# A change to a kernel

A Trainium2 kernel in raw Bass. Each change is traced through the code before it is run; then its result is given, and at the end why.

## The inputs

From the reference program:

~~~python
D_MODEL = 1024
BATCH = 1
SEQ = 512
DEPTH = 2
A_WIDTH = 512
A_GROUPS = 8
A_CHUNK = 128
B_HEADS = 8
B_NOPE = 64
B_ROPE = 32
B_VDIM = 64
B_QK = B_NOPE + B_ROPE
B_Q_LORA = 384
B_KV_LORA = 256
Q_BLOCK = 128
ROPE_BASE = 10000.0
C_HEADS = 8
C_DK = 64
C_DV = 64
C_CONV = 4
C_CHUNK = 64
C_QKV = C_HEADS * (2 * C_DK + C_DV)
C_Z = C_HEADS * C_DV
N_BRANCH = 3
BRANCH_WIDTH = 512
D_FF = 4 * D_MODEL
EPS = 1e-6
SPLIT_SIZES = (A_WIDTH, A_WIDTH, B_Q_LORA, B_KV_LORA, B_ROPE, C_QKV, C_Z, C_HEADS, C_HEADS, N_BRANCH * D_MODEL)
D_IN = 2 * A_WIDTH + B_Q_LORA + B_KV_LORA + B_ROPE + C_QKV + C_Z + 2 * C_HEADS + N_BRANCH * D_MODEL
kernel_name = "hybrid_gated_gmlp_mla_deltanet"
_drawn_inputs = setup_inputs
def setup_inputs(seed: int = 0) -> dict:
    key = jax.random.key(seed)
    ks = jax.random.split(key, 24)
    f32 = jnp.float32
    def nrm(k, shape, scale):
        return jax.random.normal(k, shape, f32) * scale
    def gain(k, shape):
        return 1.0 + 0.02 * jax.random.normal(k, shape, f32)
    x = jax.random.normal(ks[0], (BATCH, SEQ, D_MODEL), f32)
    offset = jax.random.randint(ks[1], (BATCH, 1), 0, 4096, dtype=jnp.int32)
    positions = offset + jnp.arange(SEQ, dtype=jnp.int32)[None, :]
    dt = jnp.exp(jax.random.uniform(ks[15], (DEPTH, C_HEADS), f32) * (jnp.log(0.1) - jnp.log(0.001)) + jnp.log(0.001))
    return {
        "x": x,
        "positions": positions,
        "norm1_g": gain(ks[2], (DEPTH, D_MODEL)),
        "w_in": nrm(ks[3], (DEPTH, D_MODEL, D_IN), D_MODEL ** -0.5),
        "sgu_norm_g": gain(ks[4], (DEPTH, A_WIDTH)),
        "w_spatial": nrm(ks[5], (DEPTH, A_GROUPS, A_CHUNK, A_CHUNK), A_CHUNK ** -0.5),
        "b_spatial": gain(ks[6], (DEPTH, A_GROUPS, A_CHUNK)),
        "q_lat_norm_g": gain(ks[7], (DEPTH, B_Q_LORA)),
        "w_q_up": nrm(ks[8], (DEPTH, B_Q_LORA, B_HEADS * B_QK), B_Q_LORA ** -0.5),
        "kv_lat_norm_g": gain(ks[9], (DEPTH, B_KV_LORA)),
        "w_kv_up": nrm(ks[10], (DEPTH, B_KV_LORA, B_HEADS * (B_NOPE + B_VDIM)), B_KV_LORA ** -0.5),
        "q_norm_g": gain(ks[11], (DEPTH, B_QK)),
        "k_norm_g": gain(ks[12], (DEPTH, B_QK)),
        "conv_w": nrm(ks[13], (DEPTH, C_CONV, C_QKV), C_CONV ** -0.5),
        "a_log": jnp.log(jax.random.uniform(ks[14], (DEPTH, C_HEADS), f32, 1.0, 16.0)),
        "dt_bias": dt + jnp.log(-jnp.expm1(-dt)),
        "o_norm_g": gain(ks[16], (DEPTH, C_DV)),
        "w_branch": nrm(ks[17], (DEPTH, N_BRANCH, BRANCH_WIDTH, D_MODEL), BRANCH_WIDTH ** -0.5),
        "w_out": nrm(ks[18], (DEPTH, D_MODEL, D_MODEL), D_MODEL ** -0.5),
        "norm2_g": gain(ks[19], (DEPTH, D_MODEL)),
        "w_ff1": nrm(ks[20], (DEPTH, D_MODEL, D_FF), D_MODEL ** -0.5),
        "w_ff2": nrm(ks[21], (DEPTH, D_FF, D_MODEL), D_FF ** -0.5),
    }
def setup_inputs(seed=0):
    import zlib
    import numpy as np
    out = dict(_drawn_inputs(seed))
    spreads = {}
    factors = {'norm1_g': 2.69,
     'sgu_norm_g': 8.0,
     'b_spatial': 6.48,
     'q_lat_norm_g': 8.0,
     'kv_lat_norm_g': 8.0,
     'q_norm_g': 8.0,
     'k_norm_g': 8.0,
     'o_norm_g': 6.561}
    for name, (base, spread) in spreads.items():
        noise = np.random.default_rng([zlib.crc32(name.encode()), seed]).standard_normal(out[name].shape)
        drawn = base * np.exp(spread * noise) if base else spread * noise
        out[name] = __import__('jax').numpy.asarray(drawn.astype(out[name].dtype))
    for name, factor in factors.items():
        out[name] = (out[name] * factor).astype(out[name].dtype)
    return out
~~~

## The kernel

This version passes the check below. Parts that the changes do not touch are left out, as marked.

~~~python
from contextlib import ExitStack
import numpy as np
import concourse.bass as bass
from concourse import mybir
F32 = mybir.dt.float32
F32R = mybir.dt.float32r
I32 = mybir.dt.int32
BF16 = mybir.dt.bfloat16
ALU = mybir.AluOpType
ACT = mybir.ActivationFunctionType
AX = mybir.AxisListType
P = 128
DEPTH = 2
SEQ = 512
D = 1024
TT = SEQ // P
KD = D // P
A_WIDTH, A_GROUPS = 512, 8
HEADS = 8
PAIRS = HEADS // 2
NOPE, ROPE, VDIM = 64, 32, 64
QK = NOPE + ROPE
Q_LORA, KV_LORA = 384, 256
CHUNK, CDIM = 64, 64
# ... lines 25 to 28 left out
ROPE_BASE = 10000.0
# ... lines 30 to 37 left out
C_B = C_Z + 512
# ... lines 39 to 45 stand in the diff
    + [("lat", j) for j in range(5)] + [("z", j) for j in range(4)] + [("av", j) for j in range(3)]
# ... lines 47 to 69 left out
RAW, RING = 2, 4
FF0 = UNIT_NO[("ff1", 0)]
assert U % RING == 0 and FF0 % RING == 0
CST = {}
# ... lines 74 to 76 left out
    CST[_name] = (_at, _at + _n)
    _at += _n
NCST = _at
NCST_F32 = CST["pair"][0]
LOW, STACK = 32, 32 + HEADS
PRM = {}
# ... lines 83 to 85 left out
    PRM[_name] = (_at, _at + _n)
    _at += _n
NPRM = _at
ROUND = 1.5 * 2.0 ** 23
TWO_PI = (6.28125, 8117 * 2.0 ** -22, 2 * np.pi - 6.28125 - 8117 * 2.0 ** -22)
ROPE_STEPS = 16
class Steps:
    def __init__(self):
        self.n = 0
    def next(self):
        self.n += 1
        return self.n
# ... lines 98 to 121 left out
def hybrid_trunk(nc, stream, params, x, positions, constants, out):
    with ExitStack() as ctx:
        def sb(name, shape, dt=F32):
            return ctx.enter_context(nc.sbuf_tensor(name, shape, dt))
        def sem(name):
            return ctx.enter_context(nc.semaphore(name))
        hHi, hLo = sb("hHi", [P, KD, SEQ], F32R), sb("hLo", [P, KD, SEQ], F32R)
        wraw = sb("wraw", [P, RAW, UCOLS])
        wHi, wLo = sb("wHi", [P, RING, UCOLS], F32R), sb("wLo", [P, RING, UCOLS], F32R)
        cst, prm = sb("cst", [P, NCST_F32]), sb("prm", [P, NPRM])
        identr, inclr = sb("identr", [P, P], F32R), sb("inclr", [P, CHUNK], F32R)
        identb, causalb = sb("identb", [P, P], BF16), sb("causalb", [P, P], BF16)
        headr, pairr = sb("headr", [P, HEADS, P], F32R), sb("pairr", [P, 2, PAIRS, P], F32R)
        posi, posf = sb("posi", [P, TT], I32), sb("posf", [P, TT])
        trig = sb("trig", [P, 2, TT, ROPE // 2])
        epsb, epsb64, lnscale = sb("epsb", [P, 1]), sb("epsb64", [P, 1]), sb("lnscale", [P, 1])
# ... lines 138 to 143 stand in the diff
        rowmax, negmax = sb("rowmax", [P, 2]), sb("negmax", [P, 2])
        psums, pinv = sb("psums", [P, 2, HEADS]), sb("pinv", [P, 2, HEADS])
# ... lines 146 to 151 left out
        selin = at(32, "selin", [STACK, (PAIRS + HEADS) * P])
# ... lines 153 to 156 left out
        sg, gy = at(96, "sg", tile2), at(100, "gy", tile2)
# ... lines 158 to 160 left out
        gtok, gone = at(68, "gtok", [P, TT, STACK]), at(69, "gone", [P, 2, TT, HEADS])
        lnkq, abc, late = at(70, "lnkq", [P, 2, TT, HEADS]), at(71, "abc", [P, 3, TT, HEADS]), at(75, "late", [P, TT, HEADS])
        absplit = at(72, "absplit", [P, 3, TT, STACK], F32R)
        xrow, arow, krT = at(88, "xrow", [P, SEQ]), at(90, "arow", [P, SEQ]), at(92, "krT", [ROPE, SEQ])
        bsplit, rowsr = at(64, "bsplit", [STACK, SEQ], F32R), at(66, "rowsr", [P, TT, 2, CHUNK], F32R)
# ... lines 166 to 184 left out
        biasr = at(88, "biasr", [STACK, P], F32R)
# ... lines 186 to 190 left out
        def c(name, i=0, n=None, parts=P):
            a, b = CST[name]
            return cst[0:parts, a + i * (n or 0):(a + (i + 1) * n if n else b)]
        def p(name, i=None, parts=P):
            a, b = PRM[name]
# ... lines 196 to 202 stand in the diff
        unit_high = sem("unit_high")
        split_begun = sem("split_begun")
        unit_split, unit_done = sem("unit_split"), sem("unit_done")
        x_stored, prm_loaded, x_loaded = sem("x_stored"), sem("prm_loaded"), sem("x_loaded")
        h_lo, x_copied, sq_ready = sem("h_lo"), sem("x_copied"), sem("sq_ready")
        acc_step, stat_summed, rl_done, rstd_ready = sem("acc_step"), sem("stat_summed"), sem("rl_done"), sem("rstd_ready")
# ... lines 209 to 249 left out
        vector_step, scalar_step = sem("vector_step"), sem("scalar_step")
        bank_read = [sem(f"bank_read{bank}") for bank in range(2)]
        per = PerLayer
# ... lines 253 to 260 left out
        def _(sp):
            def load_unit(n, slot):
                sp.dma_start(wraw[:, slot], stream[bass.ds(n, 1)].rearrange("a p n -> p (a n)")
                             ).then_inc(raw_loaded[slot], 16)
# ... lines 265 to 272 stand in the diff
                    sp.wait_ge(unit_split, n + slot - RAW + 1)
                    load_unit(n + slot, slot)
        @block.gpsimd
        def _(pool):
            def split(slot, loads, done_before):
                raw = slot % RAW
                pool.wait_ge(raw_loaded[raw], 16 * loads)
                pool.sem_inc(split_begun, 1)
                nc.gpsimd.tensor_scalar(wHi[:, slot], wraw[:, raw], 1.0, 0.0, ALU.mult, ALU.add).then_inc(unit_high, 1)
                pool.wait_ge(unit_high, done_before + 1)
                nc.gpsimd.tensor_tensor(wLo[:, slot], wraw[:, raw], wHi[:, slot].bitcast(F32),
                                        ALU.subtract).then_inc(unit_split, 1)
            for slot in range(RING):
                split(slot, slot // RAW + 1, slot)
            with pool.Fori(1, DEPTH * U // RING) as turn:
                n = turn * RING
                for slot in range(RING):
                    pool.wait_ge(unit_done, n + slot - RING + 1)
# ... lines 291 to 297 stand in the diff
                    return ps[:, 2 + n]
# ... lines 299 to 303 left out
                def turn_x():
                    for d in range(KD):
# ... lines 306 to 312 left out
                            last = nc.tensor.transpose(sums_bank(d)[:, t * P:(t + 1) * P], xin[:, t, d * P:(d + 1) * P], ident)
# ... lines 314 to 319 stand in the diff
                    slot = unit % RING
                    pe.wait_ge(unit_split, layer * per.unit_split + done)
                    for dd in range(4):
# ... lines 323 to 331 left out
                        for i in range(2):
                            k, w = 2 * kk + i, i * 512 + dd * P
                            last = passes(sums_bank(d), (wHi, wLo), np.s_[:, slot, w:w + P], (fHi[b], fLo[b]), np.s_[:, k], k == 0, k == 7)
# ... lines 335 to 344 left out
                def project(tile, steps=range(KD)):
                    n, u = TILE_NO[tile], UNIT_NO[tile]
                    if steps[0] == 0:
                        if n >= 2:
                            pe.wait_ge(bank_read[n % 2], layer * per.bank_read + n // 2)
                        pe.wait_ge(unit_split, layer * per.unit_split + u + 1)
                    slot = u % RING
                    for k in steps:
                        if n == 0:
                            pe.wait_ge(h_lo, layer * per.h_lo + k + 1)
                        last = passes(bank_of(n), (wHi, wLo), np.s_[:, slot, k * P:(k + 1) * P], (hHi, hLo), np.s_[:, k], k == 0, k == KD - 1)
                    if steps[-1] == KD - 1:
                        last.then_inc(unit_done, 1)
# ... lines 358 to 370 left out
                def cumulate():
                    pe.wait_ge(g_token, layer * per.g_token + 1)
                    pe.wait_ge(tri_done, 1)
# ... lines 374 to 412 left out
                def prep(tt):
# ... lines 414 to 420 left out
                    pair = 2 + 2 * (tt % 2)
# ... lines 422 to 443 left out
                def lower_products():
                    pe.wait_ge(inv_placed, layer * per.inv_placed + 1)
                    pe.wait_ge(linv_ready, layer * per.linv_ready + 2)
                    pe.wait_ge(kr_copied, layer * per.kr_copied + 1)
                    for hf in range(2):
                        for ch in range(2):
                            for n in range(16):
                                g = 16 * hf + n
                                tt, h = divmod(g, HEADS)
                                last = mm(S(2 + 2 * hf + ch)[64 * ch + 32:64 * ch + 64, 32 * n:32 * n + 32],
                                          gated[64 * ch:64 * ch + 32, tt, 0, h, 32:64], upper[64 * ch:64 * ch + 32, g], start=True, stop=True)
                            last.then_inc(lower_done, 1)
                def corner_products():
                    pe.wait_ge(inv_placed, layer * per.inv_placed + 3)
                    for hf in range(2):
                        for ch in range(2):
                            pe.wait_ge(lower_copied, layer * per.lower_copied + 2 * hf + ch + 1)
                            for n in range(16):
                                g = 16 * hf + n
                                tt, h = divmod(g, HEADS)
                                last = mm(S(2 * hf + ch)[64 * ch:64 * ch + 32, 32 * n:32 * n + 32],
                                          lower[64 * ch + 32:64 * ch + 64, g], gated[64 * ch + 32:64 * ch + 64, tt, 0, h, 32:64], start=True, stop=True)
                            last.then_inc(corner_done, 1)
# ... lines 467 to 502 left out
                def branch_out(br, first, beside=None):
                    for d2 in range(4):
# ... lines 505 to 511 left out
                        slot = u % RING
# ... lines 513 to 531 left out
                for i in range(12):
                    if i or layer:
                        project((("k", "q", "v")[i // 4], i % 4))
# ... lines 535 to 542 left out
                    if i == 9:
                        turn_rows()
                        pe.wait_ge(consts_done, 1)
# ... lines 546 to 548 left out
                for j in range(5):
# ... lines 550 to 569 stand in the diff
                        turn_delta_output(m // 2 - 2)
                project(("av", 2))
# ... lines 572 to 574 left out
                for n in range(2):
                    u = UNIT_NO[("kvup", n)]
                    slot = u % RING
                    pe.wait_ge(unit_split, layer * per.unit_split + u + 1)
                    for t in range(TT):
# ... lines 580 to 582 left out
                        for k in range(2):
                            last = passes(S(g % 4), (latHi, latLo), np.s_[:, 3 + k, t * P:(t + 1) * P],
# ... lines 585 to 590 left out
                for n in range(2):
                    u = UNIT_NO[("qup", 2 * n)]
                    slot = u % RING
# ... lines 594 to 633 left out
                def weigh_pair(pair):
                    i, j = pair // 4, pair % 4
                    pe.wait_ge(pT_copied, layer * per.pT_copied + 2 * pair + 2)
# ... lines 637 to 708 left out
                for q in range(4):
                    b = q % 2
                    for f in range(8):
                        n, slot = 8 * q + f, f % RING
# ... lines 713 to 724 left out
                    norm = 2 * layer + 2 if q == 3 and layer < DEPTH - 1 else None
                    for half in range(2):
                        for kk in range(4):
# ... lines 728 to 732 left out
                            if half and q == 3 and layer == DEPTH - 1:
                                turn_out(kk)
                if layer == DEPTH - 1:
                    for d in range(4, KD):
# ... lines 737 to 746 stand in the diff
                    act.wait_ge(h_lo, 8 * norm + d + 1)
                    nc.scalar.activation(sums_bank(d) if d else acc[:], sums_bank(d), ACT.Square).then_inc(sq_ready, 1)
                if norm % 2 == 0:
                    act.wait_ge(prm_loaded, 16 * (norm // 2 + 1))
# ... lines 751 to 757 left out
            def stream_root(norm):
                act.wait_ge(stat_summed, norm + 1)
                nc.scalar.activation(rl[:], ps[:, 4], ACT.Ln, bias=epsb[:], scale=1.0 / D).then_inc(rl_done, 1)
                act.wait_ge(rl_done, norm + 1)
                nc.scalar.activation(rstdT[:], rl[:], ACT.Exp, scale=-0.5).then_inc(rstd_ready, 1)
            def store_stream(norm):
                act.wait_ge(x_copied, 8 * norm + 8)
                act.dma_start(out.rearrange("(p a) d -> p (a d)", p=P), xT[:].rearrange("p k s -> p (k s)")).then_inc(x_stored, 16)
# ... lines 766 to 772 stand in the diff
                nc.scalar.copy(pairr[rows, ch].rearrange("p j n -> p (j n)"), selin[:, 0:PAIRS * P])
                nc.scalar.copy(headr[rows, :, 64 * ch:64 * ch + 64], selin[:, PAIRS * P:].rearrange("p (h n) -> p h n", h=HEADS)[:, :, 0:64])
                nc.scalar.copy(inclr[64 * ch:64 * ch + 64], c("incl")[64 * ch:64 * ch + 64, 64 * ch:64 * ch + 64])
# ... lines 776 to 783 stand in the diff
                def S(n):
                    return ps[:, 2 + n]
                def inverse_root(o, i, scale):
                    f(o, i, ACT.Ln, bias=epsb[0:o.shape[0]], scale=scale).then_inc(scalar_step, 1)
                    act.wait_ge(scalar_step, steps.next())
# ... lines 789 to 818 left out
                def chunk_exps(m):
# ... lines 820 to 823 left out
                    act.wait_ge(qk_bcast, layer * per.qk_bcast + m + 1)
# ... lines 825 to 836 stand in the diff
                        f(lnkq[:, 1], sums[:, 1], ACT.Ln, bias=epsb64[:], scale=float(CDIM)).then_inc(ln_done, 1)
                        act.wait_ge(cum_done, layer * per.cum_done + 1)
# ... lines 839 to 844 stand in the diff
                act.wait_ge(c_turned, layer * per.c_turned + 1)
                for ch in range(2):
                    ins = nc.scalar.copy(rowsr[64 * ch:64 * ch + STACK, :, 1],
                                         S(4)[0:STACK].rearrange("p (t c s) -> p t c s", t=TT, c=2)[:, :, ch])
                ins.then_inc(c_rows, 1)
                act.wait_ge(b_turned, layer * per.b_turned + 1)
                nc.scalar.copy(bsplit[:], S(5)[0:STACK]).then_inc(bsplit_ready, 1)
# ... lines 852 to 864 left out
                def take_z(j):
                    n = TILE_NO[("z", j)]
                    act.wait_ge(z_scaled, layer * per.z_scaled + j + 1)
                    f(szz[:, j], bank_of(n), ACT.Silu).then_inc(bank_read[n % 2], 1)
                    if j == 3:
                        act.wait_ge(bank_read[n % 2], layer * per.bank_read + n // 2 + 1)
                        act.sem_inc(z_ready, 4)
# ... lines 872 to 877 stand in the diff
                    square_lat(j)
# ... lines 879 to 882 left out
                f(linv[:, 1], S(3), ACT.Ln, bias=epsb[:], scale=1.0 / KV_LORA).then_inc(lln_done, 1)
# ... lines 884 to 890 stand in the diff
                        act.wait_ge(lower_done, layer * per.lower_done + 2 * hf + ch + 1)
# ... lines 892 to 904 stand in the diff
                        act.wait_ge(osum_ready, layer * per.osum_ready + tt - 1)
# ... lines 906 to 911 left out
                for m in range(CHUNKS):
                    tt, ch = divmod(m, 2)
                    hs = np.s_[64 * ch:64 * ch + 64]
# ... lines 915 to 923 left out
                early, final = np.s_[:, :, 0:3 * P], np.s_[:, :, 3 * P:]
# ... lines 925 to 933 left out
                def heads_scale(n, order):
                    act.wait_ge(qkss_ready, layer * per.qkss_ready + order + 1)
# ... lines 936 to 941 stand in the diff
                        if t == TT - 1:
# ... lines 943 to 964 left out
                            f(avT[:, j], avT[:, j], ACT.Gelu).then_inc(av_ready, 1)
# ... lines 966 to 971 stand in the diff
                        f(khT[0:QK, 2 * m:2 * m + 2], ps[0:QK, 2 + 2 * (m % 2):4 + 2 * (m % 2)], ACT.Copy, scale=p("kgt", 0, QK)).then_inc(qk_copied_a, 1)
# ... lines 973 to 1023 left out
                for j in range(4):
# ... lines 1025 to 1030 stand in the diff
                    act.wait_ge(h_lo, (layer + 1) * per.h_lo)
                    act.dma_start(prm[:], params[layer + 1]).then_inc(prm_loaded, 16)
# ... lines 1033 to 1038 left out
                if layer < DEPTH - 1:
# ... lines 1040 to 1042 left out
                else:
                    for d in range(KD):
                        act.wait_ge(out_turned, d + 1)
                        nc.scalar.copy(ost[:, :, d * P:(d + 1) * P], bank_of(d).rearrange("p (t n) -> p t n", t=TT)).then_inc(ost_copied, 1)
                        if d in (3, 5, 7):
                            act.wait_ge(ost_copied, d + 1)
                            cols = np.s_[(0 if d == 3 else (d - 1) * P):(d + 1) * P]
                            act.dma_start(out[:, cols].rearrange("(t p) d -> p t d", p=P), ost[:, :, cols]).then_inc(out_stored, 16)
            act.wait_ge(x_stored, 16 * DEPTH)
            act.wait_ge(prm_loaded, 16 * DEPTH)
# ... lines 1053 to 1067 stand in the diff
                else:
                    dve.wait_ge(unit_done, done + d // 4 * 4 + 4)
            def stream_low(norm, full, done):
# ... lines 1071 to 1074 left out
                def accumulate(d):
# ... lines 1076 to 1078 left out
                    nc.vector.tensor_tensor(acc[:], acc[:], sums_bank(d), ALU.add).then_inc(acc_step, 1)
                if norm % 2 == 0:
                    dve.wait_ge(prm_loaded, 16 * (norm // 2 + 1))
                for d in range(KD):
                    if norm:
                        sums_ready(d, full, done)
                        nc.vector.tensor_tensor(sums_bank(d), sums_bank(d), xT[:, d], ALU.add).then_inc(x_added, 1)
# ... lines 1086 to 1088 left out
                        accumulate(d - 2)
# ... lines 1090 to 1119 stand in the diff
                    return ps[:, 2 + n]
                def scaled(o, tile):
                    dve.wait_ge(unit_done, layer * per.unit_done + UNIT_NO[tile] + 1)
                    return tt_(o, bank_of(TILE_NO[tile]), rstdT[:], ALU.mult)
                def take(o, tile):
                    scaled(o, tile).then_inc(bank_read[TILE_NO[tile] % 2], 1)
                def branch_merge(br, first, after=None, finished=None):
                    gate = sg if first else sg2
                    for d in range(KD):
# ... lines 1129 to 1135 left out
                        dst = merged[:, d] if first == 0 else gy[:, d % 2]
# ... lines 1137 to 1140 left out
                        if first:
                            dve.wait_ge(y_read, layer * per.y_read + 8 * first + d + 1)
                            ins = tt_(merged[:, d], merged[:, d], gy[:, d % 2], ALU.add)
# ... lines 1144 to 1149 left out
                            finished(d)
# ... lines 1151 to 1173 stand in the diff
                    src, dst = bank_of(TILE_NO[(name, j)]), convd[:, i % 2]
                    scaled(src, (name, j)).then_inc(vector_step, 1)
                    dve.wait_ge(vector_step, steps.next())
                    if i >= 2:
                        dve.wait_ge(act_tile, layer * per.act_tile + i - 1)
                    ts_(dst, src, p("conv", w0 + 3), None, ALU.mult).then_inc(vector_step, 1)
                    dve.wait_ge(vector_step, steps.next())
                    for back in range(1, CONV):
                        ins = stt(dst[:, back:], src[:, 0:SEQ - back], p("conv", w0 + 3 - back), dst[:, back:], ALU.mult, ALU.add)
                        if back < CONV - 1:
                            ins.then_inc(vector_step, 1)
                            dve.wait_ge(vector_step, steps.next())
# ... lines 1186 to 1199 left out
                for i in range(9):
                    conv(i)
                    if i == 0:
                        stt(arow[0:STACK], xrow[0:STACK], -1.0, xrow[0:STACK], ALU.mult, ALU.max).then_inc(soft_abs, 1)
                    if i == 2:
                        dve.wait_ge(soft_ln, layer * per.soft_ln + 1)
                        ts_(slope[0:HEADS], expa[:], -1.0, None, ALU.mult)
# ... lines 1207 to 1212 stand in the diff
                        nc.vector.tensor_copy(gtok[:], turned)
                        for ch in range(2):
                            rows = np.s_[64 * ch:64 * ch + 64]
                            ins = nc.vector.tensor_copy(gone[rows, ch], turned[rows, :, 0:HEADS])
# ... lines 1217 to 1219 left out
                stt(abc[:, 2], lnkq[:, 0], -0.5, gsum, ALU.mult, ALU.subtract)
                stt(abc[:, 1], lnkq[:, 1], -0.5, gsum, ALU.mult, ALU.add)
                stt(abc[:, 0], lnkq[:, 0], -0.5, gsum, ALU.mult, ALU.add).then_inc(vector_step, 1)
                dve.wait_ge(vector_step, steps.next())
                tt_(late[:], abc[:, 2], glast, ALU.add).then_inc(weights_done, 1)
                tt_(abc[:, 0], abc[:, 0], gtok[:, :, LOW:STACK], ALU.add).then_inc(vector_step, 1)
                dve.wait_ge(vector_step, steps.next())
                nc.vector.tensor_copy(absplit[:, :, :, 0:HEADS], abc[:]).then_inc(vector_step, 1)
                dve.wait_ge(vector_step, steps.next())
                tt_(absplit[:, :, :, LOW:STACK], abc[:], absplit[:, :, :, 0:HEADS].bitcast(F32), ALU.subtract).then_inc(rows_split, 1)
# ... lines 1230 to 1256 left out
                for g in range(4):
                    rows = np.s_[32 * g:32 * g + 32]
# ... lines 1259 to 1269 left out
                for k in range(31):
                    part = outer[:, 0:(k + 1) * (31 - k)].rearrange("p (j i) -> p j i", j=k + 1)
                    tt_(part, xt[:, 0:k + 1, k:k + 1].broadcast_to([P, k + 1, 31 - k]),
                        lanes[:, k:k + 1, k + 1:].broadcast_to([P, k + 1, 31 - k]), ALU.mult).then_inc(inv_step, 1)
                    dve.wait_ge(inv_step, layer * per.inv_step + 2 * k + 1)
                    tt_(xt[:, 0:k + 1, k + 1:], xt[:, 0:k + 1, k + 1:], part, ALU.subtract).then_inc(inv_step, 1)
# ... lines 1276 to 1287 left out
                for g in (0, 2):
                    rows = np.s_[32 * g:32 * g + 32]
# ... lines 1290 to 1292 left out
                for g in (1, 3, 0, 2):
                    rows = np.s_[32 * g:32 * g + 32]
# ... lines 1295 to 1303 left out
                def scale_o(tt):
                    dve.wait_ge(oinv_ready, layer * per.oinv_ready + tt + 1)
                    tt_(by_head(o_tm[:, tt]), by_head(o_tm[:, tt]), ostat[:, tt].unsqueeze(2).broadcast_to([P, HEADS, 64]), ALU.mult).then_inc(on_done, 1)
                def gate_o(tt):
                    dve.wait_ge(o_token_turned, layer * per.o_token_turned + tt + 1)
                    ts = np.s_[:, :, tt * P:(tt + 1) * P]
                    stt(oval[ts], S(4 + tt % 2).rearrange("p (j n) -> p j n", j=PAIRS), p("onorm", 0), szz[ts], ALU.mult, ALU.mult).then_inc(oval_ready, 1)
                def split_o(part, done):
                    dve.wait_ge(b_hi, layer * per.b_hi + done)
                    tt_(bLo[part], oval[part], bHi[part].bitcast(F32), ALU.subtract).then_inc(b_lo, 1)
                dve.wait_ge(z_ready, layer * per.z_ready + 4)
                dve.wait_ge(state_zero, layer * per.state_zero + 1)
                for m in range(CHUNKS):
# ... lines 1317 to 1322 left out
                    tt_(sdec[:], state[:], eglb[:, :, m:m + 1].broadcast_to([P, PAIRS, P]), ALU.mult).then_inc(sdec_done, 1)
# ... lines 1324 to 1329 left out
                    tt_(state[64:128, :, 64:128], sdec[64:128, :, 64:128], upd[64:128, :, 64:128], ALU.add).then_inc(state_done, 1)
# ... lines 1331 to 1344 left out
                def latent(d):
                    if d < 5:
# ... lines 1347 to 1350 left out
                        stt(ltmp[:, d % 2], latT[:, d], g, linv[:, 0 if d < 3 else 1], ALU.mult, ALU.mult).then_inc(lat_val, 1)
# ... lines 1352 to 1359 left out
                nc.vector.tensor_copy(ktm[:, :, :, NOPE:], krope[:].unsqueeze(2).broadcast_to([P, TT, HEADS, ROPE])).then_inc(kr_placed, 1)
# ... lines 1361 to 1364 left out
                def rotate_heads(n):
# ... lines 1366 to 1380 left out
                    tt_(x2, rtmp[:, 1], other, ALU.add).then_inc(qk_ready, 1)
                ropes = S(5).rearrange("p (n i t r) -> p n i t r", n=2, i=4, t=TT)
                dve.wait_ge(trig_done, 1)
# ... lines 1384 to 1391 left out
                tt_(heads(ktm), heads(ktm), headstat[:, 1].unsqueeze(2).broadcast_to([P, TT * HEADS, QK]), ALU.mult).then_inc(qk_scaled, 1)
# ... lines 1393 to 1444 left out
                invert_sums(3)
# ... lines 1446 to 1451 stand in the diff
                dve.wait_ge(vector_step, steps.next())
                nc.vector.tensor_copy(biasr[0:HEADS], p("bsp", parts=HEADS)).then_inc(vector_step, 1)
                dve.wait_ge(vector_step, steps.next())
                tt_(biasr[LOW:LOW + HEADS], p("bsp", parts=HEADS), biasr[0:HEADS].bitcast(F32), ALU.subtract)
                dve.wait_ge(ainv_ready, layer * per.ainv_ready + 1)
                for j in range(4):
                    stt(avT[:, j], avT[:, j], p("sgu", j), ainv[:], ALU.mult, ALU.mult).then_inc(av_scaled, 1)
# ... lines 1459 to 1476 left out
                for q in range(4):
                    for n in range(8):
# ... lines 1479 to 1485 left out
                        stt(relu[:, n % 2], bank_of(n), 0.0, rstdT[:], ALU.max, ALU.mult).then_inc(relu_done, 1)
                        dve.wait_ge(relu_done, layer * per.relu_done + seen + 1)
                        tt_(bank_of(n), relu[:, n % 2], relu[:, n % 2], ALU.mult).then_inc(fsq_step, 1)
# ... lines 1489 to 1494 stand in the diff
                    else:
                        for d in range(KD):
                            sums_ready(d, full, done)
                            tt_(xT[:, d], xT[:, d], sums_bank(d), ALU.add).then_inc(x_added, 1)
def shape_constants():
    t = np.zeros((P, NCST), np.float32)
    def put(name, a):
        a = np.asarray(a, np.float32)
        t[:a.shape[0], CST[name][0]:CST[name][0] + a.reshape(a.shape[0], -1).shape[1]] = a.reshape(a.shape[0], -1)
# ... lines 1504 to 1506 left out
    put("incl", np.where(same & (i <= m), 0.0, NEG))
# ... lines 1508 to 1522 left out
    freq = (np.float32(1) / (np.float32(ROPE_BASE) ** (np.arange(half, dtype=np.float32) / np.float32(half)))).astype(np.float32)
# ... lines 1524 to 1601 left out
~~~

## The check

Each version is built for the chip and then run in the instruction-level simulator with its race detector on. The run must end, and the outputs must be finite and agree with the reference within bounds. A version can fail by a data race, a semaphore race, a deadlock, NaN or inf, wrong values, a read of memory that it has not written, or a refusal by the build. The simulator fills memory that was never written with NaN and refuses most reads of bytes that still belong to an earlier tile.

## Change 1, to the kernel above

~~~diff
--- before.py
+++ after.py
@@ -39,7 +39,7 @@
 C_A = C_B + HEADS
 GATES = C_A + HEADS
 D_IN = GATES + 3 * D
-MISC_ROPE, MISC_B, MISC_A = 0, 32, 64
+MISC_A, MISC_B, MISC_ROPE = 0, 32, 64
 TILES = (
     [("misc", 0)]
     + [("k", j) for j in range(4)] + [("q", j) for j in range(4)] + [("v", j) for j in range(4)]
@@ -138,6 +138,7 @@
         rstdT = sb("rstdT", [P, SEQ])
         token = sb("token", [P, 2, TT, HEADS])
         eglb, expa = sb("eglb", [P, PAIRS, CHUNKS]), sb("expa", [HEADS, 1])
+        sgn = sb("sgn", [STACK, 1])
         slope, tri = sb("slope", [STACK, 1]), sb("tri", [P, P])
         ostat = sb("ostat", [P, TT, HEADS])
         headstat = sb("headstat", [P, 2, TT * HEADS])
@@ -196,7 +197,7 @@
             return prm[0:parts, a:b] if i is None else prm[0:parts, a + i:a + i + 1]
         ident = c("ident")
         const_zero, tri_done = sem("const_zero"), sem("tri_done")
-        consts_in, sel_in, pos_in, consts_done = sem("consts_in"), sem("sel_in"), sem("pos_in"), sem("consts_done")
+        ident_in, tables_in, consts_done = sem("ident_in"), sem("tables_in"), sem("consts_done")
         x_in, x_turned = [sem(f"x{part}_in") for part in range(4)], sem("x_turned")
         rope_step, trig_done = sem("rope_step"), sem("trig_done")
         raw_loaded = [sem(f"raw{slot}_loaded") for slot in range(RAW)]
@@ -265,8 +266,12 @@
             for part in range(4):
                 cols = np.s_[part * 256:(part + 1) * 256]
                 sp.dma_start(xin[:, :, cols], x[:, cols].rearrange("(t p) d -> p t d", p=P)).then_inc(x_in[part], 16)
-            for slot in range(RAW):
-                load_unit(slot, slot)
+                if part % 2:
+                    load_unit(part // 2, part // 2)
+            sp.dma_start(cst[:, P:], constants[:, P:NCST_F32]).then_inc(tables_in, 16)
+            sp.dma_start(posi[:], positions).then_inc(tables_in, 16)
+            sp.dma_start(selin[:], constants[0:STACK, CST["pair"][0]:CST["sel"][1]]).then_inc(tables_in, 16)
+            sp.dma_start(prm[:, PRM["bsp"][0]:], params[0][:, PRM["bsp"][0]:]).then_inc(tables_in, 16)
             with sp.Fori(1, DEPTH * U // RAW) as turn:
                 n = turn * RAW
                 for slot in range(RAW):
@@ -291,7 +296,7 @@
                     split(slot, turn * (RING // RAW) + (slot // RAW + 1), n + slot)
         @block.tensor
         def _(pe):
-            pe.wait_ge(consts_in, 16)
+            pe.wait_ge(ident_in, 16)
             for layer in range(DEPTH):
                 mm = nc.tensor.matmul
                 def S(n):
@@ -314,6 +319,7 @@
                         last.then_inc(x_turned, 1)
                 def sum_stream(norm):
                     pe.wait_ge(acc_step, 7 * norm + 7)
+                    pe.wait_ge(tables_in, 64)
                     mm(S(2), c("ones"), acc[:], start=True, stop=True).then_inc(stat_summed, 1)
                 def wide_sums(d2s, b, unit, done, norm):
                     half, kk = d2s
@@ -550,20 +556,20 @@
                     project(("lat", j))
                     if j < 4:
                         prep(j)
+                project(("z", 0))
                 pe.wait_ge(tok_scaled, layer * per.tok_scaled + 8)
                 for t in range(TT):
                     last = nc.tensor.transpose(S(4)[:, t * ROPE:(t + 1) * ROPE], krT[:, t * P:(t + 1) * P], c("ident", parts=ROPE)[:, 0:ROPE])
                 last.then_inc(kr_turned, 1)
-                project(("z", 0))
                 for j in range(5):
                     pe.wait_ge(lsq_ready, layer * per.lsq_ready + j + 1)
                     last = mm(S(2 if j < 3 else 3), c("ones"), lsq[:, j % 2], start=j in (0, 3), stop=j in (2, 4))
                     last.then_inc(lsq_step, 1)
                 project(("z", 1))
+                lower_products()
                 project(("z", 2))
-                lower_products()
+                corner_products()
                 project(("z", 3))
-                corner_products()
                 for m in range(CHUNKS):
                     recur(m)
                     if m in (4, 6):
@@ -737,10 +743,11 @@
                         turn_out(d)
         @block.scalar
         def _(act):
-            act.dma_start(cst[:], constants[:, 0:NCST_F32]).then_inc(consts_in, 16)
-            act.dma_start(prm[:], params[0]).then_inc(prm_loaded, 16)
-            act.dma_start(posi[:], positions).then_inc(pos_in, 16)
-            act.dma_start(selin[:], constants[0:STACK, CST["pair"][0]:CST["sel"][1]]).then_inc(sel_in, 16)
+            def roots_and_exponents():
+                nc.scalar.preload_act_table_set("natural_log_exp_and_others")
+            act.dma_start(cst[:, 0:P], constants[:, 0:P]).then_inc(ident_in, 16)
+            act.dma_start(prm[:, 0:PRM["bsp"][0]], params[0][:, 0:PRM["bsp"][0]]).then_inc(prm_loaded, 16)
+            roots_and_exponents()
             def stream_high(norm, ready, count):
                 gain = "g2" if norm % 2 else "g1"
                 def square(d):
@@ -766,7 +773,7 @@
             stream_high(0, x_turned, 0)
             store_stream(0)
             stream_root(0)
-            act.wait_ge(sel_in, 16)
+            act.wait_ge(tables_in, 64)
             act.wait_ge(const_zero, 1)
             for ch in range(2):
                 rows = np.s_[64 * ch:64 * ch + STACK]
@@ -776,8 +783,6 @@
             nc.scalar.copy(identr[:], ident)
             nc.scalar.copy(identb[:], ident)
             nc.scalar.copy(causalb[:], c("causal")).then_inc(consts_done, 1)
-            act.wait_ge(rope_step, ROPE_STEPS)
-            nc.scalar.activation(trig[:], trig[:], ACT.Sin).then_inc(trig_done, 1)
             steps = Steps()
             for layer in range(DEPTH):
                 f = nc.scalar.activation
@@ -825,12 +830,14 @@
                     f(S(2 + m % 2), S(2 + m % 2), ACT.Exp).then_inc(qk_exp, 1)
                 for i in range(9):
                     if i == 1:
+                        roots_and_exponents()
                         act.wait_ge(soft_abs, layer * per.soft_abs + 1)
                         f(arow[0:STACK], arow[0:STACK], ACT.Exp, scale=-1.0).then_inc(scalar_step, 1)
                         act.wait_ge(scalar_step, steps.next())
                         f(expa[:], p("alog", parts=HEADS), ACT.Exp)
                         f(arow[0:STACK], arow[0:STACK], ACT.Ln, bias=1.0).then_inc(soft_ln, 1)
                     if i == 8:
+                        roots_and_exponents()
                         act.wait_ge(csq_summed, layer * per.csq_summed + 8)
                         sums = S(0)[:, 0:2 * TT * HEADS].rearrange("p (a t h) -> p a t h", a=2, t=TT)
                         f(lnkq[:, 0], sums[:, 0], ACT.Ln, bias=epsb[:])
@@ -839,6 +846,9 @@
                         f(eglb[:].rearrange("p j (t c) -> p c t j", c=2), S(1)[:, 256:288].rearrange("p (c t j) -> p c t j", c=2, t=TT),
                           ACT.Exp).then_inc(egl_done, 1)
                     take_conv(i)
+                    if i == 7 and layer == 0:
+                        act.wait_ge(rope_step, ROPE_STEPS)
+                        nc.scalar.activation(trig[:], trig[:], ACT.Sin).then_inc(trig_done, 1)
                 act.wait_ge(weights_done, layer * per.weights_done + 1)
                 f(token[:, 0], late[:], ACT.Exp)
                 f(token[:, 1], gtok[:, :, LOW:STACK], ACT.Exp).then_inc(token_done, 1)
@@ -872,6 +882,7 @@
                 act.wait_ge(act_tile, layer * per.act_tile + 12)
                 square_lat(0)
                 square_lat(1)
+                roots_and_exponents()
                 act.wait_ge(kr_turned, layer * per.kr_turned + 1)
                 nc.scalar.copy(krope[:], S(4)[:, 0:TT * ROPE].rearrange("p (t r) -> p t r", t=TT)).then_inc(kr_copied, 1)
                 for j in range(2, 5):
@@ -884,7 +895,7 @@
                 for n in range(2):
                     act.wait_ge(lln_done, layer * per.lln_done + n + 1)
                     f(linv[:, n], linv[:, n], ACT.Exp, scale=-0.5).then_inc(linv_ready, 1)
-                for j in range(3):
+                for j in range(2):
                     take_z(j)
                 for hf in range(2):
                     for ch in range(2):
@@ -892,13 +903,15 @@
                         rows = np.s_[64 * ch + 32:64 * ch + 64]
                         f(lower[rows, 16 * hf:16 * hf + 16].rearrange("p n s -> p (n s)"), S(2 + 2 * hf + ch)[rows], ACT.Copy, scale=-1.0
                           ).then_inc(lower_copied, 1)
-                take_z(3)
+                take_z(2)
                 for hf in range(2):
                     for ch in range(2):
                         rows = np.s_[64 * ch:64 * ch + 32]
                         act.wait_ge(corner_done, layer * per.corner_done + 2 * hf + ch + 1)
                         nc.scalar.copy(gated[rows, 2 * hf:2 * hf + 2, 0, :, 32:64],
                                        S(2 * hf + ch)[rows].rearrange("p (t h s) -> p t h s", t=2, h=HEADS)).then_inc(corner_placed, 1)
+                take_z(3)
+                roots_and_exponents()
                 def square_o(tt):
                     act.wait_ge(o_copied, layer * per.o_copied + 2 * tt + 2)
                     if tt >= 2:
@@ -936,6 +949,7 @@
                     f(headstat[:, n], headstat[:, n], ACT.Ln, bias=epsb[:], scale=1.0 / QK).then_inc(scalar_step, 1)
                     act.wait_ge(scalar_step, steps.next())
                     f(headstat[:, n], headstat[:, n], ACT.Exp, scale=-0.5, bias=lnscale[:] if n == 0 else 0.0).then_inc(qkr_ready, 1)
+                roots_and_exponents()
                 act.wait_ge(y_read, layer * per.y_read + 8)
                 for n in range(2):
                     for t in range(TT):
@@ -966,6 +980,7 @@
                 act.wait_ge(up_copied, layer * per.up_copied + 16)
                 act.wait_ge(qkss_ready, layer * per.qkss_ready + 1)
                 f(qksq[:], qtm[:], ACT.Square).then_inc(qksq_ready, 1)
+                roots_and_exponents()
                 for m in range(5):
                     act.wait_ge(qk_turned, layer * per.qk_turned + m + 1)
                     if m < 4:
@@ -1025,6 +1040,7 @@
                     act.wait_ge(bval_ready, layer * per.bval_ready + j + 1)
                     nc.scalar.copy(bHi[:, j], aval[:, j]).then_inc(b_hi, 1)
                 branch_gates(0, 2)
+                roots_and_exponents()
                 stream_high(2 * layer + 1, x_added, layer * per.x_added)
                 stream_root(2 * layer + 1)
                 if layer < DEPTH - 1:
@@ -1053,15 +1069,15 @@
             act.wait_ge(out_stored, 48)
         @block.vector
         def _(dve):
-            turns = Steps()
+            turns, steps = Steps(), Steps()
             nc.vector.memset(headr[:].bitcast(F32), 0.0)
             nc.vector.memset(pairr[:].bitcast(F32), 0.0).then_inc(const_zero, 1)
             nc.vector.memset(slope[:], -1.0)
+            nc.vector.memset(sgn[LOW:], -1.0)
+            nc.vector.memset(sgn[0:LOW], 1.0)
             nc.vector.memset(epsb[:], EPS)
             nc.vector.memset(epsb64[:], CDIM * EPS)
             nc.vector.memset(lnscale[:], float(np.log(QK ** -0.5)))
-            dve.wait_ge(consts_in, 16)
-            nc.vector.tensor_scalar(tri[:], c("incl"), -1.0, None, ALU.is_ge).then_inc(tri_done, 1)
             def sums_ready(d, full, done):
                 if d % 4 < 3:
                     dve.wait_ge(sums_full, full + d // 4 * 3 + d % 4 + 1)
@@ -1090,30 +1106,38 @@
                 low(KD - 1)
                 accumulate(KD - 2)
                 accumulate(KD - 1)
+            def zero_rows():
+                nc.vector.memset(rowsr[:].bitcast(F32), 0.0)
+                nc.vector.memset(absplit[:].bitcast(F32), 0.0)
+                nc.vector.memset(gone[:], 0.0).then_inc(vector_step, 1)
+                dve.wait_ge(vector_step, steps.next())
+            def rotation_angles():
+                dve.wait_ge(tables_in, 64)
+                nc.vector.tensor_copy(posf[:], posi[:]).then_inc(rope_step, 1)
+                dve.wait_ge(rope_step, turns.next())
+                ang = [gy[:, n, 0:TT * 16].rearrange("p (t r) -> p t r", t=TT) for n in range(2)]
+                cyc = gy[:, 0, TT * 16:2 * TT * 16].rearrange("p (t r) -> p t r", t=TT)
+                for n in range(2):
+                    nc.vector.tensor_tensor(ang[n], posf[:].unsqueeze(2).broadcast_to([P, TT, 16]),
+                                                       c("freq").unsqueeze(1).broadcast_to([P, TT, 16]), ALU.mult).then_inc(rope_step, 1)
+                    dve.wait_ge(rope_step, turns.next())
+                    nc.vector.tensor_scalar(cyc, ang[n], float(1 / (2 * np.pi)), 0.25 * n, ALU.mult, ALU.add).then_inc(rope_step, 1)
+                    dve.wait_ge(rope_step, turns.next())
+                    nc.vector.tensor_scalar(cyc, cyc, ROUND, -ROUND, ALU.add, ALU.add).then_inc(rope_step, 1)
+                    dve.wait_ge(rope_step, turns.next())
+                    for part in TWO_PI:
+                        nc.vector.scalar_tensor_tensor(ang[n], cyc, -part, ang[n], ALU.mult, ALU.add).then_inc(rope_step, 1)
+                        dve.wait_ge(rope_step, turns.next())
+                    if n:
+                        nc.vector.tensor_scalar(ang[n], ang[n], float(np.pi / 2), None, ALU.add).then_inc(rope_step, 1)
+                        dve.wait_ge(rope_step, turns.next())
+                    nc.vector.tensor_scalar(trig[:, n], ang[n], 3.1415925, -3.1415925, ALU.min, ALU.max).then_inc(rope_step, 1)
+                    dve.wait_ge(rope_step, turns.next())
+                assert turns.n == ROPE_STEPS, turns.n
+            zero_rows()
             stream_low(0, 0, 0)
-            dve.wait_ge(pos_in, 16)
-            nc.vector.tensor_copy(posf[:], posi[:]).then_inc(rope_step, 1)
-            dve.wait_ge(rope_step, turns.next())
-            ang = [gy[:, n, 0:TT * 16].rearrange("p (t r) -> p t r", t=TT) for n in range(2)]
-            cyc = gy[:, 0, TT * 16:2 * TT * 16].rearrange("p (t r) -> p t r", t=TT)
-            for n in range(2):
-                nc.vector.tensor_tensor(ang[n], posf[:].unsqueeze(2).broadcast_to([P, TT, 16]),
-                                                   c("freq").unsqueeze(1).broadcast_to([P, TT, 16]), ALU.mult).then_inc(rope_step, 1)
-                dve.wait_ge(rope_step, turns.next())
-                nc.vector.tensor_scalar(cyc, ang[n], float(1 / (2 * np.pi)), 0.25 * n, ALU.mult, ALU.add).then_inc(rope_step, 1)
-                dve.wait_ge(rope_step, turns.next())
-                nc.vector.tensor_scalar(cyc, cyc, ROUND, -ROUND, ALU.add, ALU.add).then_inc(rope_step, 1)
-                dve.wait_ge(rope_step, turns.next())
-                for part in TWO_PI:
-                    nc.vector.scalar_tensor_tensor(ang[n], cyc, -part, ang[n], ALU.mult, ALU.add).then_inc(rope_step, 1)
-                    dve.wait_ge(rope_step, turns.next())
-                if n:
-                    nc.vector.tensor_scalar(ang[n], ang[n], float(np.pi / 2), None, ALU.add).then_inc(rope_step, 1)
-                    dve.wait_ge(rope_step, turns.next())
-                nc.vector.tensor_scalar(trig[:, n], ang[n], 3.1415925, -3.1415925, ALU.min, ALU.max).then_inc(rope_step, 1)
-                dve.wait_ge(rope_step, turns.next())
-            assert turns.n == ROPE_STEPS, turns.n
-            steps = Steps()
+            dve.wait_ge(tables_in, 64)
+            nc.vector.tensor_scalar(tri[:], c("incl"), -1.0, None, ALU.is_ge).then_inc(tri_done, 1)
             for layer in range(DEPTH):
                 tt_, ts_, stt = nc.vector.tensor_tensor, nc.vector.tensor_scalar, nc.vector.scalar_tensor_tensor
                 def S(n):
@@ -1151,23 +1175,15 @@
                     if first == 2:
                         dve.wait_ge(m_hi, layer * per.m_hi + 8)
                         tt_(fLo[0][:, 7], merged[:, 7], fHi[0][:, 7].bitcast(F32), ALU.subtract).then_inc(m_lo, 1)
-                dve.wait_ge(stat_summed, layer * per.stat_summed + 1)
-                nc.vector.memset(rowsr[:].bitcast(F32), 0.0)
-                nc.vector.memset(absplit[:].bitcast(F32), 0.0)
-                nc.vector.memset(gone[:], 0.0)
-                nc.vector.memset(xrow[0:40], 0.0).then_inc(vector_step, 1)
-                dve.wait_ge(vector_step, steps.next())
                 dve.wait_ge(unit_done, layer * per.unit_done + UNIT_NO[("misc", 0)] + 1)
                 b0 = bank_of(0)
                 dve.wait_ge(rstd_ready, layer * per.rstd_ready + 1)
-                rows = np.s_[MISC_A:MISC_A + HEADS]
-                tt_(b0[rows], b0[rows], rstdT[rows], ALU.mult).then_inc(vector_step, 1)
-                rows = np.s_[MISC_B:MISC_B + HEADS]
-                stt(xrow[32:32 + HEADS], b0[rows], -1.0, rstdT[rows], ALU.mult, ALU.mult)
-                dve.wait_ge(vector_step, steps.next())
-                ts_(xrow[0:HEADS], b0[MISC_A:MISC_A + HEADS], p("dt", parts=HEADS), None, ALU.add)
+                stt(xrow[0:STACK], b0[0:STACK], sgn[:], rstdT[0:STACK], ALU.mult, ALU.mult).then_inc(vector_step, 1)
                 rows = np.s_[MISC_ROPE:MISC_ROPE + ROPE]
                 tt_(krT[:], b0[rows], rstdT[rows], ALU.mult).then_inc(bank_read[TILE_NO[("misc", 0)] % 2], 1)
+                dve.wait_ge(vector_step, steps.next())
+                ts_(xrow[0:HEADS], xrow[0:HEADS], p("dt", parts=HEADS), None, ALU.add).then_inc(vector_step, 1)
+                dve.wait_ge(vector_step, steps.next())
                 def conv(i):
                     name, j = ("k", "q", "v")[i // 4], i % 4
                     w0 = ({"q": 0, "k": 4, "v": 8}[name] + j) * CONV
@@ -1207,6 +1223,8 @@
                         stt(xrow[0:STACK], xrow[0:STACK], 0.0, arow[0:STACK], ALU.max, ALU.add).then_inc(soft_done, 1)
                         dve.wait_ge(soft_done, layer * per.soft_done + 1)
                         ts_(xrow[0:STACK], xrow[0:STACK], slope[:], None, ALU.mult).then_inc(decay_rows, 1)
+                    if i == 6 and layer == 0:
+                        rotation_angles()
                     if i == 4:
                         dve.wait_ge(g_turned, layer * per.g_turned + 1)
                         turned = S(1)[:, 0:TT * STACK].rearrange("p (t r) -> p t r", t=TT)
@@ -1446,6 +1464,7 @@
                 take(auT[:, 3], ("au", 3))
                 normalise(3)
                 outputs_low(3)
+                dve.wait_ge(tables_in, 64)
                 tt_(p("wsp").rearrange("p (g n) -> p g n", g=8), p("wsp").rearrange("p (g n) -> p g n", g=8),
                                        c("tril").unsqueeze(1).broadcast_to([P, 8, P]), ALU.mult).then_inc(wsp_masked, 1)
                 nc.vector.memset(biasr[:].bitcast(F32), 0.0).then_inc(vector_step, 1)
@@ -1489,6 +1508,8 @@
                         dve.wait_ge(fsq_step, layer * per.fsq_step + seen + 1)
                         dve.wait_ge(f_hi, layer * per.f_hi + seen + 1)
                         tt_(fLo[q % 2][:, n], bank_of(n), fHi[q % 2][:, n].bitcast(F32), ALU.subtract).then_inc(f_lo, 1)
+                    if q == 3 and layer < DEPTH - 1:
+                        zero_rows()
                     full, done = layer * per.sums_full + 6 * q + 6, layer * per.unit_done + q * 16 + FF0 + 8
                     if q == 3 and layer < DEPTH - 1:
                         stream_low(2 * layer + 2, full, done)
~~~

### Trace

1. Hunks in order.
- The `MISC_*` row numbers swap: A at 0, B at 32, rope at 64.
- New `sgn` [40,1].
- `consts_in`, `sel_in`, `pos_in` become `ident_in`, `tables_in`.
- SP queue: `load_unit` is interleaved with the x loads, then four DMAs increment `tables_in`.
- PE: waits on `ident_in`, then `tables_in` in `sum_stream`; `project(("z", 0))` precedes the `krT` transposes into S(4); `lower_products` precedes z2 and `corner_products` precedes z3.
- ACT: split cst/prm loads, table preloads, Sin moved after `take_conv(7)`, `take_z` reordered.
- DVE: `sgn` memsets, `zero_rows` (rowsr, absplit, gone) hoisted, `rotation_angles` (gy, trig) moved to i == 6, tri moved, new xrow/krT arithmetic, a `tables_in` wait before wsp, and a second `zero_rows` at q == 3 of layer 0.

2. Load counts. Part 1 calls `load_unit(0, 0)` and part 3 calls `load_unit(1, 1)`, so both RAW slots are loaded once and `raw_loaded[0]` and `raw_loaded[1]` each reach 16, as `16 * loads` with loads = 1 expects. The Fori at turn 1 starts at n = 2, unchanged. Four DMAs share `tables_in`. The Trainium skill's DMA page warns that intermediate values of a shared semaphore identify nothing, but every printed wait is for 64, the whole total, so all four have landed by then.

3. Who reads cst before it lands? PE first uses `ident`, covered by `ident_in` 16, provided ident occupies columns 0:128; the CST list is left out. `c("ones")` is first used in `sum_stream`, after `pe.wait_ge(tables_in, 64)`. ACT copies `c("incl")`, `c("causal")` and `selin` after its own 64. ACT also reads ident without an `ident_in` wait. It comes after `stream_root(0)`, which waited on `stat_summed`, and PE reached that only past `ident_in`. That chain orders it. DVE reads incl, freq and tril each after a 64 wait. No printed reader is uncovered.

4. prm. Columns below bsp arrive by ACT with `prm_loaded` 16; bsp and beyond arrive by SP. DVE masks `p("wsp")` after `dve.wait_ge(tables_in, 64)` and reads `p("bsp")` later on that queue. The PRM order is left out, so whether some other name lies past bsp cannot be read. The layer 1 reload writes all of prm from ACT, which already waited for 64, so it cannot cross the first SP write. The final `prm_loaded` 32 still matches 16 + 16.

5. xrow arithmetic. Formerly rows 0:8 were b0·rstd + dt, rows 32:40 were −b0·rstd, and rows 8:32 were zero. Now `stt(xrow[0:STACK], b0[0:STACK], sgn[:], rstdT[0:STACK], ...)` gives +b0·rstd on 0:32 and −b0·rstd on 32:40. dt is then added on 0:8 after a `vector_step` wait. Are rows 8:32 defined? The misc projection writes all 128 PSUM rows from `k * P:(k + 1) * P`, so they hold products of the packed columns; the packer is left out, and zero pad columns would give zeros. All 40 rows are written, so dropping the memset leaves no NaN row.

6. Legality there: one PSUM tensor (b0), one SBUF tensor (rstdT), and `sgn` and xrow starting at partition 0. The krT op reads PSUM 64:96 and rstdT 64:96 and writes krT 0:32; only one tensor is in SBUF, so the two-SBUF-input hazard does not arise. `memset(sgn[LOW:])` covers 32:40. `zero_rows` waits on a later memset of the same strict FIFO, so sgn is complete before its use. `bank_read` rides on krT, issued after the stt that also reads b0; FIFO order puts both reads before the release.

7. Vector steps. `zero_rows` makes one increment and one `next()`; the stt and ts_ make one each, each with a wait. The old block's pairs are gone with their `next()` calls. The `Steps` object is now made before layer 0, and the second `zero_rows` pairs too. Rope: 1 + 2·(1+1+1+3+1) + 1 = 16 equals `ROPE_STEPS`.

8. Does the Sin move deadlock? DVE runs conv(6), then `rotation_angles`, which waits only on `tables_in` and itself, so rope_step reaches 16. ACT waits for it after `take_conv(7)`, which needs conv(7). conv(7) needs `act_tile` 6 and conv(8) needs 7, and ACT finished tile 8 before its wait. No cycle. Angles now use gy at 100 during the convolutions. Whether another conv-phase buffer shares those bytes lies in omitted lines. `trig_done` still precedes the ropes on DVE.

9. PE reorder, bank_read side. Tile numbers: lat 13 to 17, z0 to z3 18 to 21. z0 needs `bank_read[0]` 9, which is tiles through 16 (lat 3). This was demanded before too, but now ahead of the krT transposes. ACT does `square_lat(0)` and `(1)` and then waits `kr_turned`; z0 needs no later ACT work on the printed lines. z2 needs `bank_read[0]` 10, so z0 taken; z3 needs z1 taken. ACT now takes z0 and z1, copies lower, takes z2, places corner, takes z3: the same order as PE.

10. Could DVE close a cycle? `lower_products` waits `inv_placed` 1 before z2 is projected. If DVE scaled z2 before that first placement it would hang; likewise z3 before placement 3. The z scaling lines are left out, so this stays unproven, not found. PSUM: lower uses S(2) to S(5) with `linv_ready` 2 and `kr_copied` waited inside, corner uses S(0) to S(3) under `lower_copied`, and the z banks are the separate ps 0 and 1.

11. `take_z(3)` after the corner copies: its wait for `bank_read[1]` ≥ 11 is met by its own Silu, tile 21 being the eleventh odd tile. DVE needs `z_ready` only before the chunk loop, and PE projects z3 before `recur(0)`. That closes.

12. `zero_rows` early. In layer 0 it runs before `stream_low(0)`, on arena 66 to 74, perhaps under xin's load; xin's place is omitted. In layer 0's q == 3, the q == 2 branch already ran `sums_ready(d, full, done)` for every d, so PE is done with fHi[0]/fLo[0]; fHi[1]/fLo[1] may still be read. The removed `stat_summed` wait guarded these memsets. The new xrow write is after `rstd_ready`, which implies it. The printed lines show no overlap of these zeroed ranges with a live buffer.

13. Table preloads touch no data. The Trainium skill puts exp and ln in one set, `natural_log_exp_and_others`; Silu, Sin and Gelu loads are placed before their activations.

14. Weighing. No printed line yields a fault. The riskiest new accesses are the hoisted `zero_rows` (a race if aliased) and the lower/z2 order (a deadlock if DVE scales z2 first). For the new xrow read, `rstd_ready` and the vector_step waits close it. A pass is expected, with a race or a hang as the remaining risk.

Verdict before the run: it passes the check (chance of passing: 71 in 100).

### Result

The version passed the check.

## Why change 1 passed

A near version failed with a data race:

~~~text
RaceCondition: Single-core race (core 0)
WRITE(sgn) without proper synchronization with prior op WRITE(sgn) which is DVE instruction #4, but this WRITE is only synchronized with DVE instructions through #0.
Prior Instruction I-11565 : DVE Memset out=[dt.float32@sgn_set:[[1, 40], [1, 1]]] mode=Const constant=3212836864 
Current Instruction I-11566 : DVE Memset out=[dt.float32@sgn_set:[[1, 32], [1, 1]]] mode=Const constant=1065353216 
~~~

From that version to this one:

~~~diff
--- before.py
+++ after.py
@@ -1074,5 +1074,5 @@
             nc.vector.memset(pairr[:].bitcast(F32), 0.0).then_inc(const_zero, 1)
             nc.vector.memset(slope[:], -1.0)
-            nc.vector.memset(sgn[:], -1.0)
+            nc.vector.memset(sgn[LOW:], -1.0)
             nc.vector.memset(sgn[0:LOW], 1.0)
             nc.vector.memset(epsb[:], EPS)
~~~

The easiest place to break is the new `sgn` column, which must hold +1 in rows 0:32 and -1 in rows 32:40. Two adjacent DVE memsets fill it with no wait between them. In this version `nc.vector.memset(sgn[LOW:], -1.0)` writes rows 32:40 and `nc.vector.memset(sgn[0:LOW], 1.0)` writes rows 0:32. With `LOW` = 32 and `STACK` = 40 they share no byte and together cover all 40 rows, so no order between them is needed.

The near version wrote `sgn[:]`, all 40 rows. Its message names that memset, `[1, 40]`, as DVE instruction #4 and the next, `[1, 32]`, as a WRITE synchronized only through #0. Rows 0:32 were written twice. The rule comes from the message: two overlapping writes on DVE need proper synchronization between them, such as a completion wait or an explicit drain, and adjacent queue positions do not count as that.

The later reader is `stt(xrow[0:STACK], b0[0:STACK], sgn[:], ...)`. Before it, `zero_rows()` increments `vector_step` on its last memset, issued after both sgn memsets, and waits for it. That completion covers both sgn writes. The Trainium skill's VectorE page says the pipeline DRAIN does not make a same-engine read after write safe. How the overlapping pair would behave on a chip was not run.

The trace in hindsight. The forecast was right. Step 6 decided the sgn place, but only in part: it notes that `memset(sgn[LOW:])` "covers 32:40" and that the wait in `zero_rows` comes before the reader. It never asks whether the two sgn memsets overlap, the one point on which the near version fails. 

Steps 3, 4, 5, 8, 10 and 12 rested on left-out lines: the CST and PRM order, the packer, the users of gy, the z scaling, and the arena with xin. The pass settles, for the simulator, that none of these gives a race, a hang or values out of bounds: the hoisted `zero_rows` and the order of `lower_products` before z2 both hold.

To carry over. When a change fills one new buffer by two unwaited memsets on the Vector queue, check that their ranges are disjoint and cover every row read, and that a completion wait or an explicit drain on that queue stands between them and the first reader on that queue.
